# A change to a kernel

A Trainium2 kernel in Tile for eight cores. Each change is traced through the code before it is run; then its result is given, and at the end why.

## The inputs

From the reference program:

~~~python
D_MODEL = 1024
BATCH = 1
SEQ = 256
DEPTH = 2
CHUNK = 64
N_MIXERS = 2
N_HEADS_A = 16
HEAD_DIM_A = D_MODEL // N_HEADS_A
LEFT_CHUNKS = 8
BAND = (LEFT_CHUNKS + 1) * CHUNK
REL_CLIP = 128
N_HEADS_B = 16
HEAD_DIM_B = D_MODEL // N_HEADS_B
SB_BLOCK = 128
D_FF = 2816
ALPHA = (2.0 * DEPTH) ** 0.25
BETA = (8.0 * DEPTH) ** -0.25
LN_EPS = 1e-5
N_A_LAYERS = (DEPTH + N_MIXERS - 1) // N_MIXERS
N_B_LAYERS = DEPTH // N_MIXERS
kernel_name = "hybrid_chunked_relbias_stickbreaking_macaron_deepnorm"
_drawn_inputs = setup_float32
def setup_float32(seed: int = 0) -> dict:
    key = jax.random.key(0)
    ks = jax.random.split(key, 16)
    d_sc = D_MODEL ** -0.5
    f_sc = D_FF ** -0.5
    x = jax.random.normal(ks[0], (BATCH, SEQ, D_MODEL), jnp.float32)
    def qkv_weights(k, n):
        kq, kk, kv = jax.random.split(k, 3)
        wq = jax.random.normal(kq, (n, D_MODEL, D_MODEL), jnp.float32) * d_sc
        wk = jax.random.normal(kk, (n, D_MODEL, D_MODEL), jnp.float32) * d_sc
        wv = jax.random.normal(kv, (n, D_MODEL, D_MODEL), jnp.float32) * (d_sc * BETA)
        return jnp.concatenate([wq, wk, wv], axis=-1)
    w_qkv_a = qkv_weights(ks[1], N_A_LAYERS)
    w_o_a = jax.random.normal(ks[2], (N_A_LAYERS, D_MODEL, D_MODEL), jnp.float32) * (d_sc * BETA)
    rel_bias = jax.random.normal(ks[3], (2 * REL_CLIP + 1, N_HEADS_A), jnp.float32) * 0.5
    w_qkv_b = qkv_weights(ks[4], N_B_LAYERS)
    w_o_b = jax.random.normal(ks[5], (N_B_LAYERS, D_MODEL, D_MODEL), jnp.float32) * (d_sc * BETA)
    ffn_w_gate = jax.random.normal(ks[6], (DEPTH, 2, D_MODEL, D_FF), jnp.float32) * d_sc
    ffn_w_up = jax.random.normal(ks[7], (DEPTH, 2, D_MODEL, D_FF), jnp.float32) * d_sc
    ffn_w_down = jax.random.normal(ks[8], (DEPTH, 2, D_FF, D_MODEL), jnp.float32) * (f_sc * BETA)
    ln_g = 1.0 + 0.02 * jax.random.normal(ks[9], (DEPTH, 3, D_MODEL), jnp.float32)
    ln_b = 0.02 * jax.random.normal(ks[10], (DEPTH, 3, D_MODEL), jnp.float32)
    return {"x": x, "w_qkv_a": w_qkv_a, "w_o_a": w_o_a, "rel_bias": rel_bias,
            "w_qkv_b": w_qkv_b, "w_o_b": w_o_b, "ffn_w_gate": ffn_w_gate,
            "ffn_w_up": ffn_w_up, "ffn_w_down": ffn_w_down, "ln_g": ln_g, "ln_b": ln_b}
def setup_float32(seed=0):
    import zlib
    import numpy as np
    out = dict(_drawn_inputs(seed))
    spreads = {}
    factors = {'rel_bias': 4.443}
    for name, (base, spread) in spreads.items():
        noise = np.random.default_rng([zlib.crc32(name.encode()), seed]).standard_normal(out[name].shape)
        drawn = base * np.exp(spread * noise) if base else spread * noise
        out[name] = __import__('jax').numpy.asarray(drawn.astype(out[name].dtype))
    for name, factor in factors.items():
        out[name] = (out[name] * factor).astype(out[name].dtype)
    return out
def setup_inputs():
    return {k: jnp.asarray(v).astype(jnp.bfloat16) for k, v in setup_float32(0).items()}
~~~

## The kernel

This version passes the check below.

~~~python
import concourse.bass as bass
from concourse import mybir
BF = mybir.dt.bfloat16
F32 = mybir.dt.float32
AF = mybir.ActivationFunctionType
ALU = mybir.AluOpType
AX = mybir.AxisListType
R8 = ("core_a", "core_b", "hbm")
D, S, DFF = 1024, 256, 2816
DT = D // 128
HALF = 128
NS = {"f": [(0, 0, 512, 512), (1, 0, 256, 512), (1, 256, 256, 513)],
      "a": [(0, 0, 256, 512), (0, 256, 256, 513), (1, 0, 256, 512), (1, 256, 256, 513)]}
DX = 514
OWN = 16
FC = DFF // 8
FT = [0, 128, FC - 128]
ALPHA = 4.0 ** 0.25
EPS = 1e-5
NEG = -1.0e30
BIG = 1.0e18
def input_shard_spec():
    return {
        "w_o_a": (None, R8, None),
        "w_o_b": (None, R8, None),
        "rel_bias": (None, R8),
        "ffn_w_gate": (None, None, None, R8),
        "ffn_w_up": (None, None, None, R8),
        "ffn_w_down": (None, None, R8, None),
    }
def kernel(tc, ins, outs):
    nc = tc.nc
    x, out = ins["x"], outs[0]
    from contextlib import ExitStack
    with ExitStack() as ctx:
        const = ctx.enter_context(tc.sbuf_pool(name="const", bufs=1))
        wpool = ctx.enter_context(tc.sbuf_pool(name="weights", bufs=1))
        xch = ctx.enter_context(tc.sbuf_pool(name="xch", bufs=1))
        sb = ctx.enter_context(tc.sbuf_pool(name="sb", bufs=2))
        pmm = ctx.enter_context(tc.psum_pool(name="pmm", bufs=4))
        pdn = ctx.enter_context(tc.psum_pool(name="pdn", bufs=2))
        pln = ctx.enter_context(tc.psum_pool(name="pln", bufs=2))
        pid = nc.sync.partition_id()
        xt = const.tile([128, 2, D], BF, name="xt")
        xo = const.tile([2 * OWN, D], BF, name="xo")
        gbt = const.tile([96, 128], BF, name="gbt")
        tb = const.tile([128, 2, 2], BF, name="tb")
        tb2 = const.tile([1, 2], BF, name="tb2")
        wg, wu, wd = {}, {}, {}
        for i in range(2):
            for j in range(2):
                wg[i, j] = wpool.tile([128, DT, FC], BF, name=f"wg{i}{j}")
                wu[i, j] = wpool.tile([128, DT, FC], BF, name=f"wu{i}{j}")
                wd[i, j] = wpool.tile([128, 3, D], BF, name=f"wd{i}{j}")
        wqkv = [wpool.tile([128, DT, 3, 128], BF, name=f"wqkv{i}") for i in range(2)]
        wo = [wpool.tile([128, 1, D], BF, name=f"wo{i}") for i in range(2)]
        def ld_gate(i, j, k0, k1):
            return nc.sync.dma_start(out=wg[i, j][:, k0:k1, :], in_=ins["ffn_w_gate"][i, j].rearrange("(k p) f -> p k f", p=128)[:, k0:k1, :])
        def ld_up(i, j, k0, k1):
            return nc.sync.dma_start(out=wu[i, j][:, k0:k1, :], in_=ins["ffn_w_up"][i, j].rearrange("(k p) f -> p k f", p=128)[:, k0:k1, :])
        def ld_down(i, j, part=None):
            src = ins["ffn_w_down"][i, j]
            r = []
            if part != 1:
                r.append(nc.sync.dma_start(out=wd[i, j][:, 0:2, :], in_=src[0:256, :].rearrange("(k p) d -> p k d", p=128)))
            if part != 0:
                r.append(nc.sync.dma_start(out=wd[i, j][32:128, 2, :], in_=src[256:352, :]))
            return tuple(r)
        def ld_qkv(i, c):
            w = ins["w_qkv_a" if i == 0 else "w_qkv_b"][0]
            return nc.sync.dma_start(
                out=wqkv[i][:, :, c, :],
                in_=w.rearrange("(k p) f -> p k f", p=128)[:, :, bass.ds(pid * 128 + c * D, 128)])
        def ld_wo(i):
            return nc.sync.dma_start(out=wo[i][:, 0, :], in_=ins["w_o_a" if i == 0 else "w_o_b"][0])
        nc.sync.dma_start(out=xt[:, 0, :], in_=x[0, 0:128, :])
        ld_gate(0, 0, 0, 4)
        ld_gate(0, 0, 4, 8)
        nc.sync.dma_start(out=xt[:, 1, :], in_=x[0, 128:256, :])
        ld_up(0, 0, 0, 4)
        ld_up(0, 0, 4, 8)
        nc.scalar.dma_start(out=tb[:], in_=ins["rel_bias"][0:256, :].rearrange("(c p) h -> p c h", p=128))
        nc.scalar.dma_start(out=tb2[:], in_=ins["rel_bias"][256:257, :])
        for h in range(2):
            nc.sync.dma_start(out=xo[h * OWN:(h + 1) * OWN, :], in_=x[0, bass.ds(pid * OWN + h * HALF, OWN), :])
        ld_down(0, 0)
        nc.sync.dma_start(out=gbt[0:48, :], in_=ins["ln_g"].rearrange("i j (k p) -> (i j k) p", p=128))
        nc.sync.dma_start(out=gbt[48:96, :], in_=ins["ln_b"].rearrange("i j (k p) -> (i j k) p", p=128))
        ident = const.tile([128, 128], BF, name="ident")
        nc.gpsimd.memset(ident[:], 0.0)
        nc.gpsimd.affine_select(out=ident[:], in_=ident[:], compare_op=ALU.not_equal, fill=1.0, base=0,
                                pattern=[[-1, 128]], channel_multiplier=1)
        antij = const.tile([128, 128], BF, name="antij")
        nc.gpsimd.memset(antij[:], 0.0)
        nc.gpsimd.affine_select(out=antij[:], in_=antij[:], compare_op=ALU.not_equal, fill=1.0, base=-127,
                                pattern=[[1, 128]], channel_multiplier=1)
        nc.scalar.preload_act_table_set("natural_log_exp_and_others")
        eps = const.tile([128, 1], F32, name="eps")
        negm = const.tile([128, 128], BF, name="negm")
        ones = const.tile([128, 128], BF, name="ones")
        one1 = const.tile([1, 128], BF, name="one1")
        identf = const.tile([32, 32], F32, name="identf")
        self_ = const.tile([128, OWN], F32, name="self")
        sel = const.tile([128, OWN], BF, name="sel")
        nsel8 = const.tile([128, DT, OWN], BF, name="nsel8")
        warm = const.tile([128, 512], BF, name="warm")
        ntri = const.tile([128, 128], F32, name="ntri")
        nones = const.tile([128, 128], F32, name="nones")
        nc.gpsimd.memset(nones[:], -1.0)
        nc.gpsimd.affine_select(out=ntri[:], in_=nones[:], compare_op=ALU.is_ge, fill=0.0, base=0,
                                pattern=[[-1, 128]], channel_multiplier=1)
        def constants():
            nc.vector.memset(warm[:], 0.0)
            nc.vector.memset(eps[:], EPS)
            nc.gpsimd.memset(wd[0, 0][0:32, 2, :], 0.0)
            nc.gpsimd.memset(negm[:], 0.0)
            nc.gpsimd.affine_select(out=negm[:], in_=negm[:], compare_op=ALU.is_gt, fill=NEG, base=0,
                                    pattern=[[-1, 128]], channel_multiplier=1)
            for ij in ((0, 1), (1, 0), (1, 1)):
                nc.gpsimd.memset(wd[ij][0:32, 2, :], 0.0)
            nc.vector.memset(ones[:], 1.0 / D)
            nc.vector.memset(one1[:], 1.0)
            nc.vector.tensor_copy(identf[:], ident[0:32, 0:32])
            nc.vector.tensor_reduce(out=self_[:], in_=ident[:].rearrange("p (r t) -> p t r", r=8), axis=AX.X, op=ALU.add)
            nc.vector.tensor_copy(sel[:], self_[:])
            nc.vector.tensor_scalar_mul(nsel8[:], self_[:].unsqueeze(1).to_broadcast([128, DT, OWN]), -1.0 / D)
        xT0 = [const.tile([128, DT, HALF], BF, name=f"xT0{h}") for h in range(2)]
        def load_xT(h):
            for n in range(2):
                tp = pdn.tile([128, 4, HALF], BF, name="tp", tag="dn")
                for k in range(4):
                    nc.tensor.transpose(tp[:, k, :], xt[:, h, (n * 4 + k) * 128:(n * 4 + k + 1) * 128], ident[:])
                (nc.scalar.copy if n else nc.vector.tensor_copy)(xT0[h][:, n * 4:(n + 1) * 4, :], tp[:])
        def warm_up(n):
            wp = pdn.tile([128, 512], F32, name="wp", tag="dn")
            for _ in range(n):
                nc.tensor.matmul(wp[:], warm[:, 0:128], warm[:], start=True, stop=True)
        gb = const.tile([128, 96], F32, name="gb")
        mbs = const.tile([128, 6], F32, name="mbs")
        bc = const.tile([128, 48], F32, name="bc")
        bbf = const.tile([128, 48], BF, name="bbf")
        def load_ln_consts():
            gp = pln.tile([128, 96], BF, name="gp", tag="ln")
            nc.tensor.transpose(gp[:], gbt[:], ident[0:96, 0:96])
            nc.vector.tensor_copy(gb[:], gp[:])
            nc.vector.tensor_copy(bbf[:], gb[:, 48:96])
        def setup_ln_consts():
            bp = pln.tile([128, 48], F32, name="bp", tag="ln")
            nc.tensor.matmul(bp[:], ones[:], bbf[:], start=True, stop=True)
            nc.vector.tensor_reduce(out=mbs[:], in_=bp[:].rearrange("p (l k) -> p l k", l=6), axis=AX.X, op=ALU.add)
            nc.vector.tensor_tensor(out=bc[:].rearrange("p (l k) -> p l k", l=6), in0=gb[:, 48:96].rearrange("p (l k) -> p l k", l=6),
                                    in1=mbs[:].unsqueeze(2).to_broadcast([128, 6, DT]), op=ALU.subtract)
            nc.vector.tensor_scalar_mul(bc[:], bc[:], ALPHA)
        ax = {}
        def setup_residual():
            xp = pln.tile([128, DT, 2 * OWN], BF, name="xp", tag="ln")
            for k in range(DT):
                nc.tensor.transpose(xp[:, k, :], xo[:, k * 128:(k + 1) * 128], ident[0:2 * OWN, 0:2 * OWN])
            xs = const.tile([128, DT, 2 * OWN], BF, name="xs")
            nc.vector.tensor_copy(xs[:], xp[:])
            mp = pln.tile([128, 2 * OWN], F32, name="mp", tag="ln")
            for k in range(DT):
                nc.tensor.matmul(mp[:], ones[:], xs[:, k, :], start=(k == 0), stop=(k == DT - 1))
            xc = const.tile([128, DT, 2 * OWN], F32, name="xc")
            nc.vector.tensor_tensor(out=xc[:], in0=xs[:], in1=mp[:].unsqueeze(1).to_broadcast([128, DT, 2 * OWN]), op=ALU.subtract)
            for h in range(2):
                ax[h] = sb.tile([128, DT, OWN], F32, name=f"ax{h}")
                nc.vector.tensor_scalar_mul(ax[h][:], xc[:, :, h * OWN:(h + 1) * OWN], ALPHA)
        scr = nc.dram_tensor("relscr", [2, 384], BF)
        biasF = const.tile([128, 2, 256], BF, name="biasF")
        def setup_bias():
            rp = pln.tile([2, 384], F32, name="rp", tag="ln")
            nc.tensor.matmul(rp[:, 256:384], tb[:, 0, :], antij[:], start=True, stop=True)
            nc.tensor.matmul(rp[:, 128:256], tb[:, 1, :], antij[:], start=True, stop=True)
            nc.tensor.matmul(rp[:, 0:128], tb2[:], one1[:], start=True, stop=True)
            rb = const.tile([2, 384], BF, name="rb")
            nc.vector.tensor_copy(rb[:], rp[:])
            nc.sync.dma_start(out=scr[:, :], in_=rb[:])
            ld_qkv(0, 0)
            for h in range(2):
                base = scr[h, :]
                src = bass.AP(tensor=base.tensor, offset=base.offset, ap=[[1, 128], [1, 256]])
                nc.sync.dma_start(out=biasF[:, h, :], in_=src)
        NL = 6
        plan = [("f", 0, 0), ("a", 0), ("f", 0, 1), ("f", 1, 0), ("a", 1), ("f", 1, 1)]
        recv = {(l, h): [xch.tile([128, DX], BF, name=f"recv{l}{h}{n}") for n in range(2)] for l in range(NL) for h in range(2)}
        full = {(l, h): [xch.tile([128, 8, DT // 2, OWN], BF, name=f"full{l}{h}{n}") for n in range(2)] for l in range(NL - 1) for h in range(2)}
        outf = {h: [xch.tile([128, D // 2], BF, name=f"outf{h}{n}") for n in range(2)] for h in range(2)}
        shared = [t[:] for p in list(recv.values()) + list(full.values()) + list(outf.values()) for t in p]
        cc = ctx.enter_context(tc.collective(replica_groups=[list(range(8))], shared_outs=shared, sems=8 * NL))
        sems = iter(cc.sems)
        pending = []
        def load_behind(ins):
            if ins is not None and pending:
                for f in pending.pop(0):
                    r = f()
                    for d in (r if isinstance(r, tuple) else (r,)):
                        tc.add_manual_dep(d.ins, ins.ins.name,
                                          mybir.DependencyInfo(mybir.DependencyClass.Sync, mybir.DependencyReason.DATA),
                                          reason="load behind exchange")
        def exchange(dst, src, behind, **kw):
            s = next(sems)
            inc = cc.remote_dma_broadcast_einops(dst, src, remote_sem=s, **kw)
            cc.wait_inc(s, inc, acquire=[dst], expected_ns=1600)
            load_behind(behind)
        def xk(l, h, k):
            if l == 0:
                return xT0[h][:, k, :].rearrange("p (r t) -> p r t", r=8)
            return full[l - 1, h][k // 4][:, :, k % 4, :]
        parts = {(n, h): [const.tile([128, DX], BF, name=f"part{n}{h}{q}") for q in range(2)] for n in range(2) for h in range(2)}
        for p in parts.values():
            nc.gpsimd.memset(p[0][:, DX - 1:DX], 0.0)
        def scatter(l, h, lhs_list, w, scale):
            nk = len(lhs_list)
            pieces = NS[plan[l][0]]
            for n, (q, c0, cw, ca) in enumerate(pieces):
                part = parts[l % 2, h][q]
                on_dve = n % 2 == 1
                ps = (pmm if on_dve else pdn).tile([128, cw], F32, name="dn", tag="mm" if on_dve else "dn")
                for kk, lhs in enumerate(lhs_list):
                    nc.tensor.matmul(ps[:], lhs, w[:, kk, q * 512 + c0:q * 512 + c0 + cw], start=(kk == 0), stop=(kk == nk - 1))
                acc = part[:, ca:ca + 1]
                with nc.allow_low_precision(reason="the engine sums in float32; the sums are rounded once, as the rows are"):
                    if on_dve:
                        done = nc.vector.tensor_scalar(part[:, c0:c0 + cw], ps[:], scale, None, op0=ALU.mult, op1=ALU.add, accum_out=acc)
                    else:
                        done = nc.scalar.activation(part[:, c0:c0 + cw], ps[:], AF.Copy, scale=scale, accum_out=acc)
                if q == 0 and pieces[n + 1][0] == 1:
                    exchange(recv[l, h][0][:], part[:], None, rearrange="R (S t) f -> S (R t) f")
                    yield
            exchange(recv[l, h][1][:], part[:], done, rearrange="R (S t) f -> S (R t) f")
        def ffn(l, h, i, j):
            hT = sb.tile([128, 3, HALF], BF, name="hT")
            sg = sb.tile([128, 3, HALF], F32, name="sg")
            def mm(t, w, f, n, k0=0, k1=DT):
                for k in range(k0, k1):
                    nc.tensor.matmul(t[:, n, :].rearrange("p (r t) -> p r t", r=8), w[i, j][:, k, FT[f]:FT[f] + 128], xk(l, h, k),
                                     start=(k == 0 and n == 0), stop=(k == DT - 1), skip_group_check=True)
            s01, s2 = sg[:, 0:2, :], sg[:, 2, :]
            g01 = pmm.tile([128, 2, HALF], F32, name="g01", tag="mm")
            mm(g01, wg, 0, 0, 0, 4)
            mm(g01, wg, 1, 1, 0, 4)
            yield
            mm(g01, wg, 0, 0, 4, 8)
            mm(g01, wg, 1, 1, 4, 8)
            nc.scalar.activation(s01, g01[:], AF.Exp, scale=-1.0)
            nc.vector.tensor_scalar_min(s01, s01, BIG)
            g2 = pmm.tile([128, 1, HALF], F32, name="g2", tag="mm")
            mm(g2, wg, 2, 0)
            nc.scalar.activation(s2, g2[:, 0, :], AF.Exp, scale=-1.0)
            nc.vector.tensor_scalar_min(s2, s2, BIG)
            yield
            nc.scalar.activation(s01, s01, AF.Ln, bias=1.0)
            nc.scalar.activation(s01, s01, AF.Exp, scale=-1.0)
            yield
            nc.scalar.activation(s2, s2, AF.Ln, bias=1.0)
            nc.scalar.activation(s2, s2, AF.Exp, scale=-1.0)
            nc.vector.tensor_tensor(out=s01, in0=s01, in1=g01[:], op=ALU.mult)
            yield
            up, utag = (pln, "ln") if l == 0 and h == 0 else (pmm, "mm")
            u01 = up.tile([128, 2, HALF], F32, name="u01", tag=utag)
            mm(u01, wu, 0, 0)
            mm(u01, wu, 1, 1)
            u2 = up.tile([128, 1, HALF], F32, name="u2", tag=utag)
            mm(u2, wu, 2, 0, 0, 2)
            nc.vector.tensor_tensor(out=hT[:, 0:2, :], in0=s01, in1=u01[:], op=ALU.mult)
            nc.vector.tensor_tensor(out=s2, in0=s2, in1=g2[:, 0, :], op=ALU.mult)
            yield
            mm(u2, wu, 2, 0, 2, 8)
            nc.vector.tensor_tensor(out=hT[:, 2, :], in0=s2, in1=u2[:, 0, :], op=ALU.mult)
            yield
            yield from scatter(l, h, [hT[:, f, :] for f in range(3)], wd[i, j], 0.5)
        kT = [const.tile([128, S], BF, name=f"kT{i}") for i in range(2)]
        vv = [const.tile([128, 2, 128], BF, name=f"vv{i}") for i in range(2)]
        qz = {}
        for h in range(2):
            for hd in range(2):
                qz[h, hd] = const.tile([128, HALF], BF, name=f"qz{h}{hd}")
                nc.gpsimd.memset(qz[h, hd][(1 - hd) * 64:(1 - hd) * 64 + 64, :], 0.0)
        def attn(l, h, i):
            proj = [pmm.tile([128, HALF], F32, name=f"proj{c}", tag="mm") for c in range(3)]
            kTh = kT[i][:, h * HALF:(h + 1) * HALF]
            vT = sb.tile([128, HALF], BF, name="vT")
            for c, k0 in ((0, 0), (1, 0), (0, 4), (1, 4), (2, 0), (2, 4)):
                for k in range(k0, k0 + 4):
                    nc.tensor.matmul(proj[c][:].rearrange("p (r t) -> p r t", r=8), wqkv[i][:, k, c, :], xk(l, h, k),
                                     start=(k == 0), stop=(k == DT - 1))
                if k0 == 0:
                    continue
                if c == 0:
                    for hd in range(2):
                        r = slice(hd * 64, hd * 64 + 64)
                        nc.scalar.activation(qz[h, hd][r, :], proj[0][r, :], AF.Copy, scale=0.125)
                else:
                    nc.vector.tensor_copy(kTh if c == 1 else vT[:], proj[c][:])
            nb = h + 1
            nk = HALF * nb
            ss, es = [], []
            for hd in range(2):
                s = pmm.tile([128, 256], F32, name=f"s{hd}", tag="mm")
                ss.append(s)
                if i == 0:
                    nc.tensor.matmul(s[:, 0:nk], antij[:], biasF[:, hd, 256 - nk:256], start=True, stop=False)
                    nc.tensor.matmul(s[:, 0:nk], qz[h, hd][:], kT[i][:, 0:nk], start=False, stop=True)
                else:
                    for b in range(nb):
                        sl = s[:, b * 128:(b + 1) * 128]
                        if b == h:
                            nc.tensor.matmul(sl, negm[:], ident[:], start=(b == 0), stop=False, skip_group_check=True)
                        nc.tensor.matmul(sl, kT[i][:, b * 128:(b + 1) * 128], qz[h, hd][:], start=(b == 0 and b != h), stop=True, skip_group_check=True)
            PT = [sb.tile([128, 2, HALF], BF, name=f"PT{hd}") for hd in range(2)]
            if i == 0:
                P = [sb.tile([128, 256], BF, name=f"P{hd}") for hd in range(2)]
                nm = [sb.tile([128, 1], F32, name=f"nm{hd}") for hd in range(2)]
                sm = [sb.tile([128, 1], F32, name=f"sm{hd}") for hd in range(2)]
                for hd in range(2):
                    nc.vector.tensor_reduce(out=nm[hd][:], in_=ss[hd][:, 0:nk], axis=AX.X, op=ALU.max, negate=True)
                for hd in range(2):
                    nc.scalar.activation(P[hd][:, 0:nk], ss[hd][:, 0:nk], AF.Exp, bias=nm[hd][:], accum_out=sm[hd][:])
            else:
                es = [sb.tile([128, 256], F32, name=f"e{hd}") for hd in range(2)]
                for hd in range(2):
                    nc.scalar.activation(es[hd][:, 0:nk], ss[hd][:, 0:nk], AF.Exp)
                    nc.vector.tensor_scalar_min(es[hd][:, 0:nk], es[hd][:, 0:nk], BIG)
                for hd in range(2):
                    nc.scalar.activation(es[hd][:, 0:nk], es[hd][:, 0:nk], AF.Ln, bias=1.0)
            yield
            vp = pmm.tile([128, HALF], BF, name="vp", tag="mm")
            nc.tensor.transpose(vp[:], vT[:], ident[:])
            warm_up(2)
            for hd in range(2):
                if i == 0:
                    nc.vector.reciprocal(sm[hd][:], sm[hd][:])
                    nc.vector.tensor_scalar_mul(P[hd][:, 0:nk], P[hd][:, 0:nk], sm[hd][:])
                else:
                    nc.vector.tensor_tensor(out=es[hd][:, 0:nk], in0=es[hd][:, 0:nk], in1=ss[hd][:, 0:nk], op=ALU.max)
            nc.scalar.copy(vv[i][:, h, :], vp[:])
            yield
            if i == 0:
                for hd in range(2):
                    pt = pmm.tile([128, 2, HALF], BF, name="pt", tag="mm")
                    for b in range(nb):
                        nc.tensor.transpose(pt[:, b, :], P[hd][:, b * 128:(b + 1) * 128], ident[:])
                    if hd == 0:
                        nc.vector.tensor_copy(PT[hd][:, 0:nb, :], pt[:, 0:nb, :])
                    else:
                        nc.scalar.copy(PT[hd][:, 0:nb, :], pt[:, 0:nb, :])
            else:
                for hd in range(2):
                    for b in range(nb):
                        for c in range(b, nb):
                            nc.tensor.matmul(ss[hd][:, b * 128:(b + 1) * 128], ntri[:] if c == b else nones[:], es[hd][:, c * 128:(c + 1) * 128],
                                             start=False, stop=(c == nb - 1), skip_group_check=True)
                    nc.scalar.activation(PT[hd][:, 0:nb, :], ss[hd][:, 0:nk].rearrange("p (b q) -> p b q", b=nb), AF.Exp)
            yield
            oT_ps = pmm.tile([128, HALF], F32, name="oT", tag="mm")
            oT = sb.tile([128, HALF], BF, name="oTs")
            for hd in range(2):
                hp = slice(hd * 64, hd * 64 + 64)
                for b in range(nb):
                    nc.tensor.matmul(oT_ps[hp, :], vv[i][:, b, hp], PT[hd][:, b, :], start=(b == 0), stop=(b == nb - 1))
            nc.vector.tensor_copy(oT[:], oT_ps[:])
            warm_up(1)
            yield
            yield from scatter(l, h, [oT[:]], wo[i], 1.0)
        def bcast_dt(ap):
            return ap.unsqueeze(1).to_broadcast([128, DT, OWN])
        def bcast_t(ap):
            return ap.unsqueeze(2).to_broadcast([128, DT, OWN])
        def norm(l, h):
            i, j = divmod(l, 3)
            last = l == NL - 1
            ga = gb[:, l * 8:(l + 1) * 8]
            be = gb[:, 48 + l * 8:48 + (l + 1) * 8]
            lnp = pln.tile([128, DT + 2, OWN], F32, name="lnp", tag="ln")
            yp = lnp[:, 0:DT, :]
            for k in range(DT):
                q, c = divmod(k, 4)
                nc.tensor.matmul(yp[:, k, :], recv[l, h][q][:, c * 128:(c + 1) * 128], sel[:], start=(k == 0), stop=False, skip_group_check=True)
            pieces = NS[plan[l][0]]
            for n, (q, _, _, ca) in enumerate(pieces):
                nc.tensor.matmul(yp, recv[l, h][q][:, ca:ca + 1].to_broadcast([128, 128]), nsel8[:], start=False, stop=(n == len(pieces) - 1),
                                 skip_group_check=True)
            z = sb.tile([128, DT, OWN], F32, name="z")
            nc.vector.tensor_tensor(out=z[:], in0=yp, in1=ax[h][:], op=ALU.add)
            zsq = sb.tile([128, DT, OWN], BF, name="zsq")
            nc.scalar.activation(zsq[:], z[:], AF.Square)
            zg = sb.tile([128, DT, OWN], F32, name="zg")
            nc.gpsimd.tensor_tensor(out=zg[:], in0=z[:], in1=bcast_t(ga), op=ALU.mult)
            yield
            st = lnp[:, DT:DT + 2, :]
            for k in range(DT):
                nc.tensor.matmul(st[:, 0, :], ones[:], zsq[:, k, :], start=(k == 0), stop=(k == DT - 1))
            rstd = sb.tile([128, OWN], F32, name="rstd")
            lv = sb.tile([128, OWN], F32, name="lv")
            nc.scalar.activation(lv[:], st[:, 0, :], AF.Ln, bias=eps[:])
            nc.scalar.activation(rstd[:], lv[:], AF.Exp, scale=-0.5)
            yield
            t = sb.tile([128, DT, OWN], F32, name="t")
            xb = sb.tile([128, DT, OWN], BF, name="xb")
            hv = [slice(0, DT // 2), slice(DT // 2, DT)]
            for v in hv:
                nc.vector.tensor_tensor(out=t[:, v, :], in0=zg[:, v, :], in1=bcast_dt(rstd[:])[:, v, :], op=ALU.mult)
            for n, v in enumerate(hv):
                nc.vector.tensor_tensor(out=xb[:, v, :], in0=t[:, v, :], in1=bcast_t(be)[:, v, :], op=ALU.add)
                if not last:
                    exchange(full[l, h][n][:], xb[:, v, :], None, repeat="R p k t -> S p R k t")
            if last:
                yield
                xr = sb.tile([OWN, D], BF, name="xr")
                for n in range(2):
                    c = slice(n * 512, (n + 1) * 512)
                    op = pln.tile([OWN, 512], BF, name="op", tag="ln")
                    for k in range(4):
                        nc.tensor.transpose(op[:, k * 128:(k + 1) * 128], xb[:, n * 4 + k, :], ident[:])
                    (nc.scalar.copy if n else nc.vector.tensor_copy)(xr[:, c], op[:])
                    exchange(outf[h][n][:], xr[:, c], None, repeat="R t f -> S (R t) f")
                for n in range(2):
                    nc.sync.dma_start(out=out[0, h * HALF:(h + 1) * HALF, n * 512:(n + 1) * 512], in_=outf[h][n][:])
                return
            zb = sb.tile([128, DT, OWN], BF, name="zb")
            nc.scalar.copy(zb[:], zg[:])
            yield
            sg = st[:, 1, :]
            for k in range(DT):
                nc.tensor.matmul(sg, ones[:], zb[:, k, :], start=(k == 0), stop=(k == DT - 1))
            yield
            t1 = sb.tile([128, DT, OWN], F32, name="t1")
            nc.vector.tensor_tensor(out=t1[:], in0=zg[:], in1=bcast_dt(sg), op=ALU.subtract)
            nc.vector.tensor_tensor(out=t1[:], in0=t1[:], in1=bcast_dt(rstd[:]), op=ALU.mult)
            ax[h] = sb.tile([128, DT, OWN], F32, name=f"ax{h}")
            nc.vector.scalar_tensor_tensor(out=ax[h][:], in0=t1[:], scalar=ALPHA, in1=bcast_t(bc[:, l * 8:(l + 1) * 8]),
                                           op0=ALU.mult, op1=ALU.add)
        pending.extend([
            [lambda: ld_qkv(0, 1), lambda: ld_qkv(0, 2)],
            [lambda: ld_wo(0), lambda: ld_gate(0, 1, 0, 8)],
            [lambda: ld_up(0, 1, 0, 8), lambda: ld_down(0, 1, 0)],
            [lambda: ld_down(0, 1, 1), lambda: ld_gate(1, 0, 0, 8)],
            [lambda: ld_up(1, 0, 0, 8)],
            [lambda: ld_down(1, 0), lambda: ld_qkv(1, 0)],
            [lambda: ld_qkv(1, 1), lambda: ld_qkv(1, 2)],
            [lambda: ld_wo(1), lambda: ld_gate(1, 1, 0, 8)],
            [lambda: ld_up(1, 1, 0, 8), lambda: ld_down(1, 1, 0)],
            [lambda: ld_down(1, 1, 1)],
        ])
        def stage(l, h):
            st = plan[l]
            return ffn(l, h, st[1], st[2]) if st[0] == "f" else attn(l, h, st[1])
        def step(g):
            if g is not None:
                next(g, None)
        with tc.manual_schedule(engines={mybir.EngineType.PE, mybir.EngineType.Activation, mybir.EngineType.DVE}):
            constants()
            warm_up(5)
            load_xT(0)
            setup_bias()
            a, b = stage(0, 0), stage(0, 1)
            step(a)
            step(a)
            load_xT(1)
            for _ in range(2):
                step(a)
            step(b)
            step(b)
            for _ in range(2):
                step(a)
            for _ in range(2):
                step(b)
            setup_residual()
            step(a)
            step(a)
            load_ln_consts()
            def stages():
                for l in range(NL):
                    for h in range(2):
                        if (l, h) == (0, 0):
                            continue
                        yield l, h, b if (l, h) == (0, 1) else stage(l, h)
            other = norm(0, 0)
            first = True
            todo = list(stages())
            early = False
            for idx, (l, h, cur) in enumerate(todo):
                kind = plan[l][0]
                if first:
                    seq = "c n l c n n c n c n"
                elif kind == "f":
                    seq = "c c c n c c n c n c n c n"
                    if early:
                        seq = seq[1:]
                    if (l, h) == (NL - 1, 1):
                        seq = "c c c n c c n c n c c n"
                else:
                    seq = "c n c n c n c n c c n"
                    if h == 1:
                        seq = "c n c n c n c e n c c n"
                early = False
                for ch in seq:
                    if ch == "c":
                        step(cur)
                    elif ch == "n":
                        step(other)
                    elif ch == "l":
                        setup_ln_consts()
                    elif ch == "e":
                        step(todo[idx + 1][2])
                        early = True
                first = False
                other = norm(l, h)
                if (l, h) == (0, 1):
                    nc.vector.memset(biasF[64:128, :, 192:256], NEG)
            for _ in range(6):
                step(other)
~~~

## The check

Each version is built for the chip and then run in the instruction-level simulator with its race detector on. The run must end, and the outputs must be finite and agree with the reference within bounds. A version can fail by a data race, a semaphore race, a deadlock, NaN or inf, wrong values, a read of memory that it has not written, or a refusal by the build. The simulator fills memory that was never written with NaN and refuses most reads of bytes that still belong to an earlier tile. Tile gives a tile its slot at its first write; tiles of one tag take their slots in the order in which the code first writes them, while other ready work may be reordered; a deadlock over slots is found when the kernel is built. The race detector takes semaphore waits and drains, with what follows from them, as order. Queue order serves between TensorE's matmuls and transposes, except in the row-tile case below; on another engine it does not order a compute instruction's write after an earlier compute instruction's read, whatever the distance. It also counts as data races, when nothing orders them, two engines on one PSUM bank and 32-partition quadrant, reads included; two matmuls from different row tiles of one tiling mode into one bank and quadrant; and two Pool instructions in which different Q7 cores both read or both write the same 16 partitions, the cores being counted from each operand's start partition. A wait on an engine's compute instruction covers its earlier compute instructions. Most reads of SBUF or PSUM bytes last written under another tensor's name are refused, padding included.

## Change 1, to the kernel above

~~~diff
--- before.py
+++ after.py
@@ -232,42 +232,61 @@
         def ffn(l, h, i, j):
             hT = sb.tile([128, 3, HALF], BF, name="hT")
             sg = sb.tile([128, 3, HALF], F32, name="sg")
-            def mm(t, w, f, n, k0=0, k1=DT):
+            def mm(t, w, f, k0=0, k1=DT):
                 for k in range(k0, k1):
-                    nc.tensor.matmul(t[:, n, :].rearrange("p (r t) -> p r t", r=8), w[i, j][:, k, FT[f]:FT[f] + 128], xk(l, h, k),
-                                     start=(k == 0 and n == 0), stop=(k == DT - 1), skip_group_check=True)
-            s01, s2 = sg[:, 0:2, :], sg[:, 2, :]
-            g01 = pmm.tile([128, 2, HALF], F32, name="g01", tag="mm")
-            mm(g01, wg, 0, 0, 0, 4)
-            mm(g01, wg, 1, 1, 0, 4)
-            yield
-            mm(g01, wg, 0, 0, 4, 8)
-            mm(g01, wg, 1, 1, 4, 8)
-            nc.scalar.activation(s01, g01[:], AF.Exp, scale=-1.0)
-            nc.vector.tensor_scalar_min(s01, s01, BIG)
-            g2 = pmm.tile([128, 1, HALF], F32, name="g2", tag="mm")
-            mm(g2, wg, 2, 0)
-            nc.scalar.activation(s2, g2[:, 0, :], AF.Exp, scale=-1.0)
-            nc.vector.tensor_scalar_min(s2, s2, BIG)
-            yield
-            nc.scalar.activation(s01, s01, AF.Ln, bias=1.0)
-            nc.scalar.activation(s01, s01, AF.Exp, scale=-1.0)
-            yield
-            nc.scalar.activation(s2, s2, AF.Ln, bias=1.0)
-            nc.scalar.activation(s2, s2, AF.Exp, scale=-1.0)
-            nc.vector.tensor_tensor(out=s01, in0=s01, in1=g01[:], op=ALU.mult)
-            yield
-            up, utag = (pln, "ln") if l == 0 and h == 0 else (pmm, "mm")
-            u01 = up.tile([128, 2, HALF], F32, name="u01", tag=utag)
-            mm(u01, wu, 0, 0)
-            mm(u01, wu, 1, 1)
-            u2 = up.tile([128, 1, HALF], F32, name="u2", tag=utag)
-            mm(u2, wu, 2, 0, 0, 2)
-            nc.vector.tensor_tensor(out=hT[:, 0:2, :], in0=s01, in1=u01[:], op=ALU.mult)
-            nc.vector.tensor_tensor(out=s2, in0=s2, in1=g2[:, 0, :], op=ALU.mult)
-            yield
-            mm(u2, wu, 2, 0, 2, 8)
-            nc.vector.tensor_tensor(out=hT[:, 2, :], in0=s2, in1=u2[:, 0, :], op=ALU.mult)
+                    nc.tensor.matmul(t[:].rearrange("p (r t) -> p r t", r=8), w[i, j][:, k, FT[f]:FT[f] + 128], xk(l, h, k),
+                                     start=(k == 0), stop=(k == DT - 1))
+            def act(f, src, func, **kw):
+                nc.scalar.activation(sg[:, f, :], src, func, **kw)
+            def lnp1(f):
+                act(f, sg[:, f, :], AF.Ln, bias=1.0)
+            def expn(f, src=None):
+                act(f, sg[:, f, :] if src is None else src, AF.Exp, scale=-1.0)
+            def clamp(f):
+                nc.vector.tensor_scalar_min(sg[:, f, :], sg[:, f, :], BIG)
+            def gmul(f):
+                nc.vector.tensor_tensor(out=sg[:, f, :], in0=sg[:, f, :], in1=g[f][:], op=ALU.mult)
+            def umul(f):
+                nc.vector.tensor_tensor(out=hT[:, f, :], in0=sg[:, f, :], in1=u[f][:], op=ALU.mult)
+            g, u = [], []
+            for f in range(3):
+                gp, gtag = (pln, "ln") if (l, h) == (0, 1) and f > 0 else (pmm, "mm")
+                g.append(gp.tile([128, HALF], F32, name=f"g{f}", tag=gtag))
+            mm(g[0], wg, 0, 0, 4)
+            mm(g[1], wg, 1, 0, 4)
+            yield
+            mm(g[0], wg, 0, 4, 8)
+            expn(0, g[0][:])
+            clamp(0)
+            mm(g[1], wg, 1, 4, 8)
+            expn(1, g[1][:])
+            clamp(1)
+            lnp1(0)
+            mm(g[2], wg, 2)
+            expn(2, g[2][:])
+            clamp(2)
+            lnp1(1)
+            expn(0)
+            lnp1(2)
+            yield
+            expn(1)
+            expn(2)
+            gmul(0)
+            yield
+            for f in range(2):
+                u.append(pmm.tile([128, HALF], F32, name=f"u{f}", tag="mm"))
+            mm(u[0], wu, 0)
+            umul(0)
+            gmul(1)
+            yield
+            mm(u[1], wu, 1)
+            u.append(pmm.tile([128, HALF], F32, name="u2", tag="mm"))
+            mm(u[2], wu, 2, 0, 2)
+            gmul(2)
+            umul(1)
+            yield
+            mm(u[2], wu, 2, 2, 8)
+            umul(2)
             yield
             yield from scatter(l, h, [hT[:, f, :] for f in range(3)], wd[i, j], 0.5)
         kT = [const.tile([128, S], BF, name=f"kT{i}") for i in range(2)]
@@ -458,14 +477,12 @@
             step(a)
             step(a)
             load_xT(1)
-            for _ in range(2):
+            step(a)
+            step(b)
+            step(b)
+            for _ in range(3):
                 step(a)
             step(b)
-            step(b)
-            for _ in range(2):
-                step(a)
-            for _ in range(2):
-                step(b)
             setup_residual()
             step(a)
             step(a)
@@ -479,21 +496,25 @@
             other = norm(0, 0)
             first = True
             todo = list(stages())
+            def i_late(l):
+                return plan[l] == ("a", 1)
             early = False
             for idx, (l, h, cur) in enumerate(todo):
                 kind = plan[l][0]
                 if first:
-                    seq = "c n l c n n c n c n"
-                elif kind == "f":
-                    seq = "c c c n c c n c n c n c n"
+                    seq = "c c n l c n n c n c n"
+                elif (l, h) == (NL - 1, 1):
+                    seq = "c c n c c c n c n c c n"
+                elif kind == "f" and h == 0 and plan[l - 1][0] == "a":
+                    seq = "c c c c n c n c n c n c n"
                     if early:
                         seq = seq[1:]
-                    if (l, h) == (NL - 1, 1):
-                        seq = "c c c n c c n c n c c n"
+                elif kind == "f":
+                    seq = "c c n c c c n c n c n c n"
+                elif h == 1 and i_late(l):
+                    seq = "c n c n c n c e n c c n"
                 else:
                     seq = "c n c n c n c n c c n"
-                    if h == 1:
-                        seq = "c n c n c n c e n c c n"
                 early = False
                 for ch in seq:
                     if ch == "c":
~~~

### Trace

1. The diff, hunk by hunk.
 - `ffn`, `mm`: the column index `n` goes, the output is a whole `[128, HALF]` tile, and `start` becomes `k == 0` for each tile.
 - `ffn`, tiles: `g01` and `g2` become `g0`, `g1`, `g2`; `u01` and `u2` become `u0`, `u1`, `u2`. Tag is `"mm"` (4 slots), but for `(l, h) == (0, 1)` and `f > 0` the gates go to `pln`, tag `"ln"` (2 slots). Stage (0,0) no longer puts its ups in `"ln"`.
 - `ffn`, order: exponentials, clamps and products are done per `f` on `sg[:, f, :]` and `hT[:, f, :]`; the yields move.
 - Prologue: the order of `step(a)` and `step(b)` before `setup_residual()` changes.
 - Main loop: `i_late` is new and the strings `seq` change.

2. Segments of the new `ffn`, cut at its yields. Segment 1: half of `g0` and `g1`. Segment 2: the rest of `g0` and `g1`, all of `g2`, ending at `lnp1(2)`. Segment 3: `expn(1)`, `expn(2)`, `gmul(0)`. Segment 4: `u0`, `umul(0)`, `gmul(1)`. Segment 5: `u1`, a quarter of `u2`, `gmul(2)`, `umul(1)`. Segment 6: the rest of `u2`, `umul(2)`. Then `scatter` yields once (its three pieces have q = 0, 1, 1), which gives segments 7 and 8: 8 in all.

3. Step counts. Before the loop, `a` takes 2 + 1 + 3 = 6 steps and then 2 more, 8 in all. `b` takes 2 + 1 = 3, and `"c c n l c n n c n c n"` has 5 `c`, again 8. `"c c n c c c n c n c n c n"` has 8; `"c c c c n c n c n c n c n"` has 8, or 7 after an early one; the last string has 8. `attn` has 6 segments and its strings have 6 `c`. `norm` has 5 segments, 4 for the last layer; the first string has 5 `n`, the final one 4. No generator is left unfinished.

4. Values per `f`. For f = 0: `expn(0, g[0][:])`, `clamp(0)`, `lnp1(0)`, `expn(0)`, `gmul(0)`, `umul(0)`. For f = 1 and 2 the same chain occurs in order. The result is g/(1+exp(-g)) times u, as before. `gmul` and `umul` each take one PSUM input and one SBUF input, and write SBUF, which is legal.

5. Accumulation flags. Could `start=(k == 0)` on `g1` wipe bits of the half-accumulated `g0`? The Trainium skill's PSUM page says the first matmul of a group clears the bits of its whole bank over the written quadrants. `g0` and `g1` are now separate tiles, and PSUM tiles are padded to a bank, so the clear stays inside the tile's own bank. No partial sum is lost.

6. Slots of `"mm"` in the prologue. `a`1: `a.g0`, `a.g1`. `a`2: `a.g2`, three live. `a`3: `gmul(0)` is the last read of `a.g0`, two live. `b`1: `b.g0`, three live. `b`2 adds nothing here. `a`4: `u0` makes four, then `umul(0)` and `gmul(1)` free two: `a.g2`, `b.g0` remain. `a`5: `u1`, `u2` make four, then `gmul(2)` and `umul(1)` free two. `a`6 frees `u2`. `b`3: `gmul(0)` frees `b.g0`. The four slots suffice.

7. Slots of `"ln"` in the prologue. `pln = ctx.enter_context(tc.psum_pool(name="pln", bufs=2))` gives two. `rp` in `setup_bias` takes one, and its only read, `nc.vector.tensor_copy(rb[:], rp[:])`, precedes `b`. `b`1 writes `b.g1` and `b`2 writes `b.g2`, both under `"ln"`, so both slots are taken. Their last reads are `gmul(1)` in `b`4 and `gmul(2)` in `b`5.

8. Is either of them free when `setup_residual()` comes? The prologue after `load_xT(1)` reads: `step(a)`, `step(b)`, `step(b)`, three `step(a)`, `step(b)`, `setup_residual()`. So `b` stands after segment 3, whose only product is `gmul(0)`; it reads `b.g0`, which lies in `"mm"`. `b.g1` and `b.g2` still await their gate products. The next `c` for `b` occurs only in the main loop, after `setup_residual()`, two `step(a)` and `load_ln_consts()`.

9. What `setup_residual` asks for: `xp = pln.tile([128, DT, 2 * OWN], BF, name="xp", tag="ln")`, first written by `nc.tensor.transpose(xp[:, k, :], ...)`. This is a third live tile over two slots. It must await the release of `b.g1` (or `b.g2`), that is, `gmul(1)` on VectorE.

10. Could VectorE run `gmul(1)` ahead? The code is under `tc.manual_schedule(engines={... PE, ... Activation, ... DVE})`, by whose name and use these three engines keep the written order. In that order `nc.vector.tensor_copy(xs[:], xp[:])` precedes `gmul(1)`, and it reads what the transposes write. So the transpose waits for a slot, the slot waits for `gmul(1)`, `gmul(1)` stands behind the `xs` copy on VectorE, and the copy waits for the transpose. On TensorE, too, `u[0]` of `b`4 is behind the transposes. The cycle is closed whatever the timing.

11. Did the earlier version have this cycle? There the `"ln"` tiles before `setup_residual` were stage (0,0)'s `u01` and `u2`, read last in its segments 5 and 6, both stepped before `setup_residual()`. Stage (0,1)'s gates were in `"mm"`. The overlap therefore comes from the new `gtag` line together with only three `b` steps.

12. Remaining places. `"c c n l ..."` runs `b`4 and `b`5 before `norm(0, 0)` writes `lnp`, so those gates would be released by then; that guards `lnp` and `bp`, but not `xp`, `mp` or `gp`, all earlier. `load_ln_consts` would meet the same held slots. In later f stages all gates are in `"mm"`: at most `g0`, `g1`, `g2` plus `u0` after `gmul(0)`, four live, and the `norm` segments use `"ln"` only. No other cycle was found in these parts.

13. Weighing. The arithmetic, flags and step counts hold. The certain fault is the full `"ln"` tag at `xp`: two held slots whose releases are written after the waiting write on in-order engines. Slot cycles are found at build time, before any simulation. The one reservation is that the inner workings of `manual_schedule` are not printed; were VectorE free to hoist `gmul(1)`, the cycle would open. The forecast is a deadlock.

Verdict before the run: it deadlocks (chance of passing: 6 in 100).

### Result

The version deadlocked.

~~~text
concourse.bass_interp.DeadlockException: Deadlock detected!
Tile xp_432 (needed by I-433, InstMatmult from kernel.py::158) is waiting for a slot of tag 'ln' of pool 'pln' (bufs=2); all of that tag's slots are held by g1_361, g2_362.
If the tiles on a line above must be live at the same time, raise bufs= for their tag or give some of them another tag.
Core 0, ins I-434, InstMatmult from kernel.py::158 deadlocked waiting for instruction I-433, InstMatmult from kernel.py::158 to start in instruction I-434
Core 0, ins I-435, InstMatmult from kernel.py::158 deadlocked waiting for instruction I-433, InstMatmult from kernel.py::158 to start in instruction I-435
Core 0, ins I-437, InstMatmult from kernel.py::158 deadlocked waiting for instruction I-434, InstMatmult from kernels/tile_own_f
~~~

## Trying a fix

Step 10 found this cycle: `xp_432` wants a slot of `ln` (bufs=2) held by `g1_361` and `g2_362`, stage (0,1)'s gates. Their reads must be written before `xp`, and before `gp`; moving both setups behind segments 4 and 5 of `b` keeps the new tags.

~~~diff
--- before.py
+++ after.py
@@ -484,7 +484,9 @@
                 step(a)
             step(b)
-            setup_residual()
             step(a)
             step(a)
+            step(b)
+            step(b)
+            setup_residual()
             load_ln_consts()
             def stages():
@@ -503,5 +505,5 @@
                 kind = plan[l][0]
                 if first:
-                    seq = "c c n l c n n c n c n"
+                    seq = "n l c n n c n c n"
                 elif (l, h) == (NL - 1, 1):
                     seq = "c c n c c c n c n c c n"
~~~

`gmul(1)` and `gmul(2)` now precede `xp` on VectorE, so both `ln` slots come free; `xp`, `mp` and `gp` then follow one another. Stage (0,1) still takes 8 steps, 5 before the loop and 3 in it, and `norm(0, 0)` still gets 5 after `ax[0]` and `gb` exist. The tag `mm` never exceeds 4 live tiles. The remaining risk is a second fault in the later stages, which the build never reached. Chance of passing: 88 in 100.

The patched version passed the check.

The pass confirms that the patch cures the fault and that no second one lay behind it for the check; it was not run on a chip. "Their reads must be written before `xp`" asks too much: one freed slot would do, since `xp`, `mp` and `gp` follow one another. The residual setup is now written behind the last two segments of stage (0,0), no longer ahead of them. The hunks were tested only together.

## Why change 1 failed

A slot comes back only after the last use of its tile, and an engine that keeps the written order cannot reach that use past an instruction that waits for the slot, directly or, as the `xs` copy does here, through another engine. That a tile gets its slot at its first write comes from the check's terms. Before the change, `"ln"` held only `rp` and the ups of stage (0,0) ahead of `xp`, and all of their reads were written before it.

On a chip. The build stops while the instructions are being ordered, so no program exists and nothing reaches a chip.

The trace in hindsight. The forecast was right. Steps 7 to 10 decided it: two slots held by `b.g1` and `b.g2`, `xp` as third tile, and `gmul(1)` written behind the `xs` copy. The result settles the doubt kept in step 13, whether VectorE might hoist `gmul(1)`: the cycle stayed closed. Steps 10 and 13 rested on a reading of `manual_schedule`, whose code is left out; the patched version, which only moves calls in the written order, passed and bears that reading out. The counts of 8 segments, the steps per sequence and the four `"mm"` slots hold on recount. Step 12 overcounts: `gmul(0)` is the last read of `g0`, so after it `g1`, `g2` and `u0` make three live tiles, not four, and the slots suffice all the more. Step 11 leaves out `rp`, an `"ln"` tile whose only read comes well before `setup_residual()`. Neither slip touches the forecast.

To carry over. When a change moves tiles to another tag under a manual order, look at each first write of a tile of that tag that finds all slots held, setup helpers between generator steps included. At least one holder's last use must not wait for that write, through data or through the written order of an engine.
